# A change to a kernel

A Trainium2 kernel in raw Bass. Each change is traced through the code before it is run; then its result is given, and at the end why.

## The inputs

From the reference program:

~~~python
D_MODEL = 1024
BATCH = 1
SEQ = 1024
DEPTH = 1
DEC_BATCH = 8
DEC_SEQ = 4
PAST_LEN = 4096
PAGE_SIZE = 128
HEAD_DIM = 64
N_ATTN_HEADS = 8
N_MLSTM_HEADS = 4
N_HGRN_HEADS = 4
ATTN_WIDTH = N_ATTN_HEADS * HEAD_DIM
MLSTM_WIDTH = N_MLSTM_HEADS * HEAD_DIM
HGRN_WIDTH = N_HGRN_HEADS * HEAD_DIM
MIX_WIDTH = ATTN_WIDTH + MLSTM_WIDTH + HGRN_WIDTH
PROJ_SPLITS = (ATTN_WIDTH, ATTN_WIDTH, ATTN_WIDTH,
               MLSTM_WIDTH, MLSTM_WIDTH, MLSTM_WIDTH, MLSTM_WIDTH, N_MLSTM_HEADS, N_MLSTM_HEADS,
               HGRN_WIDTH, HGRN_WIDTH, HGRN_WIDTH, HGRN_WIDTH)
PROJ_WIDTH = 3 * ATTN_WIDTH + 4 * MLSTM_WIDTH + 2 * N_MLSTM_HEADS + 4 * HGRN_WIDTH
DILATED_PATTERNS = ((128, 1), (512, 4), (2048, 16))
MAX_WINDOW = 2048
QBLOCK = 128
N_REL_BUCKETS = 32
REL_MAX_DISTANCE = 2048
CONV_WIDTH = 4
MLSTM_CHUNK = 64
HGRN_CHUNK = 64
D_FF = 4 * D_MODEL
EPS = 1e-6
NEG_BIG = -1e30
kernel_name = 'hymba_dilated_mlstm_hgrn2_step'
~~~

The reference program's inputs, by name, type and shape:

~~~text
x_prompt: float32 [1, 1024, 1024]
x_sample: float32 [8, 4, 1024]
cache_attn_k: float32 [1, 8, 2048, 8, 64]
cache_attn_v: float32 [1, 8, 2048, 8, 64]
state_mlstm_conv: float32 [1, 8, 3, 512]
state_mlstm_C: float32 [1, 8, 4, 64, 64]
state_mlstm_n: float32 [1, 8, 4, 64]
state_mlstm_m: float32 [1, 8, 4]
state_hgrn_S: float32 [1, 8, 4, 64, 64]
rel_bias: float32 [32, 8]
g_mix: float32 [1, 1024]
w_in: float32 [1, 1024, 3592]
mlstm_gate_b: float32 [1, 2, 4]
mlstm_conv_w: float32 [1, 4, 512]
mlstm_norm_g: float32 [1, 256]
hgrn_lb_raw: float32 [1, 256]
hgrn_norm_g: float32 [1, 256]
w_out: float32 [1, 1024, 1024]
g_ffn: float32 [1, 1024]
w_up: float32 [1, 1024, 4096]
w_down: float32 [1, 4096, 1024]
g_final: float32 [1024]
~~~

## The kernel

This version passes the check below. Parts that the changes do not touch are left out, as marked.

~~~python
from contextlib import ExitStack
import numpy as np
import concourse.bass as bass
from concourse import mybir
ALU = mybir.AluOpType
ACT = mybir.ActivationFunctionType
AX = mybir.AxisListType
F32 = mybir.dt.float32
F32R = mybir.dt.float32r
F16 = mybir.dt.float16
P = 128
D = 1024
KD = D // P
S = 1024
NB, NT = 8, 4
NS = NB * NT
NTOK = S + NS
TG = NTOK // 3
H, E = 8, 64
HM = 4
NCH = S // P
NTILE = NCH + 1
# ... lines 23 to 27 left out
NLEV = 8
UW = 256
TOE = S + P - 1
NKEY = 4 * NFAR + 4 * P + NS
# ... lines 32 to 35 left out
def rows(i):
    return P if i < NCH else NS
def tile_tokens(i):
    return slice(i * P, i * P + rows(i))
def _bucket(dist):
    n = np.asarray(dist).astype(np.int32)
    scaled = np.log(np.maximum(n, 1) / 16) / np.log(2048 / 16)
# ... lines 43 to 101 left out
def program(nc, i_, o_):
    ctx = ExitStack()
    with ctx:
        def sb(name, shape):
            return ctx.enter_context(nc.sbuf_tensor(name, shape, F32))
        def sem(name):
            return ctx.enter_context(nc.semaphore(name))
        PS = ctx.enter_context(nc.psum_tensor("PS", [P, 8, 512], F32))
# ... lines 110 to 161 left out
        XH, XL = (place(n, at, 8448, F32R) for n, at in (("x_high", 30720), ("x_low", 39168)))
# ... lines 163 to 186 left out
        atts = view(R_atts, 0, a=4, s=NS)
# ... lines 188 to 193 left out
        mo = view(R_mo, 0, i=NTILE, n=256)
        hi = view(R_hi, 0, i=NTILE, n=256)
        hg = view(R_hg, 0, i=NTILE, n=256)
        ident = sb("ident", [P, P])
        gmix = sb("gmix", [P, KD])
        gffn = sb("gffn", [P, KD])
        gout = sb("gout", [P, KD])
# ... lines 201 to 205 left out
        stat = sb("stat", [P, 4, 12])
# ... lines 207 to 224 left out
        sumsq_ready, meansq_ready, rms_ready = sem("sumsq_ready"), sem("meansq_ready"), sem("rms_ready")
        xs_ready, xs_transposed = sem("xs_ready"), sem("xs_transposed")
        f_taken, f_high, f_split = sem("half_taken"), sem("half_high"), sem("half_split")
        chunk_high, chunk_split = sem("chunk_high"), sem("chunk_split")
# ... lines 229 to 244 left out
        def half(j, kk):
            return slice(4 * kk, 4 * kk + 4), tile_tokens(j)
        def last_tokens(i):
            return slice(i * P, (i + 1) * P) if i < NCH else slice(NTOK - P, NTOK)
        def product(pe, out, lhs, rhs, n):
            for k in range(n):
                (lh, ll), (rh, rl_) = lhs(k), rhs(k)
                pe.matmul(out, ll, rh, start=(k == 0), stop=False)
                pe.matmul(out, lh, rl_, start=False, stop=False)
                mm = pe.matmul(out, lh, rh, start=False, stop=(k == n - 1))
            return mm
        def product_by_columns(pe, out, terms):
            for n, (lhs, rhs) in enumerate(terms):
                w = rhs.shape[1] // 4
                for j in range(4):
                    mm = pe.matmul(out[32 * j:32 * j + 32], lhs, rhs[:, w * j:w * j + w],
                                   start=(n == 0), stop=(n == len(terms) - 1))
            return mm
# ... lines 263 to 418 left out
        W_CHUNKS = ([("g", None)] + [("t", c + n * P) for c in (MQ, MK, HQ, HF) for n in range(2)] +
# ... lines 420 to 422 left out
        NW = len(W_CHUNKS)
# ... lines 424 to 832 left out
        hrstd = sb("hrstd", [P, 2, NTILE, HM])
# ... lines 834 to 878 left out
        def d1_pe(pe, t):
# ... lines 880 to 901 left out
            def sums():
# ... lines 903 to 923 left out
                for h in range(HM):
                    mm = pe.matmul(PS[0:r, 6, h * (E + 1):(h + 1) * (E + 1)], Wm[0:r, h, 0:r], vm[0:r, c, h, :],
                                   start=True, stop=True)
                if c < NCH:
                    for a in range(2):
                        mm = pe.matmul(PS[:, 7, a * 130:(a + 1) * 130],
# ... lines 930 to 932 left out
            def sample_update(a):
# ... lines 934 to 936 left out
                for b in range(NB):
                    mm = pe.matmul(PS[:, 2 + b // 2, (b % 2) * 130:(b % 2 + 1) * 130],
# ... lines 939 to 955 left out
        def d1_dve(dve, t):
            def col(c, g, n):
                return gcol[0:rows(c), c, g, :].unsqueeze(2).to_broadcast([rows(c), HM, n])
            def weights(c):
# ... lines 960 to 971 left out
                if c == NCH:
                    dve.wait_ge(m_kd, c + 1)
                    for h in range(HM):
                        ins = dve.tensor_tensor(kdm[0:NS, :, h, :], kd[0:NS, h, :].unsqueeze(1).to_broadcast([NS, NB, E]),
# ... lines 976 to 981 left out
            def outputs(c):
                r = rows(c)
                dve.wait_ge(g2, c + 1)
                if c < NCH:
                    for a, h2, pt in halves():
                        ins = dve.scalar_tensor_tensor(Cst[pt, a, :], Cst[pt, a, :], glc[pt, a, c:c + 1],
# ... lines 988 to 1035 left out
        X = [view(r, 0, l=NX, a=2, t=P) for r in R_x]
# ... lines 1037 to 1058 left out
        def d2_gps(pool, u):
# ... lines 1060 to 1097 left out
            if u == 4 * NCH - 3:
                pool.wait_ge(h_prod, NTILE)
                pool.wait_ge(h_zero, 1)
                for a in range(2):
                    ins = pool.tensor_copy(masked_q(hqm_flat[a])[1],
# ... lines 1103 to 1134 left out
        def d2_dve(dve, u):
# ... lines 1136 to 1148 left out
            def state(c):
                dve.wait_ge(ho_psum, c + 1)
                for a, h2, pt in halves():
                    ins = dve.scalar_tensor_tensor(Sst[pt, a, :], Sst[pt, a, :], eb[pt, a, c % 3:c % 3 + 1],
# ... lines 1153 to 1172 left out
            if u >= 7 and u % 4 == 3:
                c = u // 4 - 1
                dve.wait_ge(ho_copied, c + 1)
                dve.tensor_reduce(hstat[0:rows(c), 1, c, :], osq[0:rows(c)], AX.X, ALU.add).then_inc(ho_taken, 1)
            if u == 38:
                for a in range(2):
                    dve.wait_ge(hu_psum, a + 1)
                    for h2 in range(2):
# ... lines 1181 to 1184 left out
                        dve.tensor_tensor(Sss[pt, :, a, :].rearrange("p (x y) e -> p x y e", y=4),
                                          tmpS[pt].rearrange("p (x y) e -> p x y e", y=4), upd, ALU.add).then_inc(h_upd, 1)
        def d2_pe(pe, u):
# ... lines 1188 to 1213 left out
            def apply(j):
# ... lines 1215 to 1230 left out
                if c < NCH:
                    mm = pe.matmul(o, X[c % 3][pt, NLEV - 1, a, 0:r], Sst[pt, a, :], start=False, stop=True)
                else:
                    pe.wait_ge(h_zero, 2)
                    for b in range(NB):
                        mm = pe.matmul(o, masked_q(hqm_flat[a])[0][pt, b, :], Sss[pt, b, a, :], start=False, stop=(b == NB - 1))
                mm.then_inc(inter_done, 1)
            def state(c):
                if c < NCH:
# ... lines 1240 to 1242 left out
                    for a in range(2):
                        mm = pe.matmul(PS[:, 7, 256 + a * P:256 + (a + 1) * P], kl[:, a * P:(a + 1) * P],
                                       hi[:, c, a * P:(a + 1) * P], start=True, stop=True)
                    mm.then_inc(ho_psum, 1)
                else:
                    pe.wait_ge(h_masked, 1)
                    for a in range(2):
                        for b in range(NB):
                            mm = pe.matmul(PS[:, 2 + 2 * a + b // 4, (b % 4) * P:(b % 4 + 1) * P], klm[0:NS, b, a * P:(a + 1) * P],
                                           hi[0:NS, c, a * P:(a + 1) * P], start=True, stop=True)
                        mm.then_inc(hu_psum, 1)
# ... lines 1254 to 1265 left out
        PT = [view(R_pt, n * S, k=NCH, q=P) for n in range(2)]
# ... lines 1267 to 1319 left out
        def phase_c_pe(pe):
            def scores(p):
# ... lines 1322 to 1325 left out
                for c in range(0, nk, 512):
                    for h2 in range(2):
                        part = slice(64 * h2, 64 * h2 + 64)
                        mm = pe.matmul(PS[:, 2 * h2 + c // 512, 0:min(512, nk - c)],
                                       aqk[part, hp, i * P:(i + 1) * P], aqk[part, 4 + hp, c:min(c + 512, nk)],
                                       start=True, stop=True)
                        if c + 512 >= nk:
                            mm.then_inc(s_psum, 1)
# ... lines 1334 to 1339 left out
            for n in range(2):
                mm = pe.matmul(PS[:, 4 + n, 0:NKEY // 2], rexp, keyrows[:, n * (NKEY // 2):(n + 1) * (NKEY // 2)],
                               start=True, stop=True)
            mm.then_inc(bkey_psum, 1)
            pe.wait_ge(bkey_ready, 2)
            for p in range(NP):
# ... lines 1346 to 1363 left out
                for k in range(i + 1):
                    for h2 in range(2):
                        mm = pe.matmul(PS[64 * h2:64 * h2 + 64, 6 + p % 2, 0:P], va[:, k, 2 * hp + h2, 0:E], PT[h2][:, k, :],
                                       start=(k == 0), stop=(k == i))
                mm.then_inc(o_psum, 1)
# ... lines 1369 to 1385 left out
        def phase_c_act(act):
# ... lines 1387 to 1395 left out
            for p in range(NP):
# ... lines 1397 to 1401 left out
                act.activation(mixa[:, hp, i * P:(i + 1) * P], PS[:, 6 + p % 2, 0:P], ACT.Copy).then_inc(o_taken, 1)
# ... lines 1403 to 1409 left out
        def phase_c_dve(dve):
            def biases(p):
# ... lines 1412 to 1419 left out
                for h2 in range(2):
# ... lines 1421 to 1423 left out
                    dve.tensor_tensor_reduce(PB[n % 6][:, 0:nk], scores, (GS[h2][:, 256 - nk:] if hp and i < 2 else G[h2][:, S - nk:]), -1.0, 3e38,
                                             ALU.add, ALU.min, negm[:, n % 6:n % 6 + 1]).then_inc(biased, 1)
# ... lines 1426 to 1434 left out
            for t in range(NT):
                pt = slice(32 * t, 32 * t + 32)
                ins = dve.tensor_copy(rexp[pt, :].rearrange("p (b h t) -> p b h t", b=4, h=H)[:, :, :, t],
                                      ra[pt, :].unsqueeze(1).to_broadcast([32, 4, H]))
            ins.then_inc(rexp_ready, 1)
# ... lines 1440 to 1444 left out
            for n in range(2):
                dve.tensor_tensor(R_bkey[n], PS[:, 4 + n, 0:NKEY // 2], keymask[:, n * (NKEY // 2):(n + 1) * (NKEY // 2)],
                                  ALU.add).then_inc(bkey_ready, 1)
# ... lines 1448 to 1455 left out
            for hp in range(4):
                for h2 in range(2):
                    pt = slice(64 * h2, 64 * h2 + 64)
                    ins = dve.tensor_copy(qblk[pt, hp, :, 2 * hp + h2, :], sample(aqk[pt, hp, :]))
            link("dve", dve, ins)
# ... lines 1461 to 1490 left out
        def phase_e_sync(sp):
# ... lines 1492 to 1495 left out
            load_chunks(sp, 0, KD)
# ... lines 1497 to 1510 left out
        def phase_e_pe(pe):
            for J in range(NJ + 1):
                if J < NJ:
                    g, k = J // NKT, J % NKT
                    for b in range(4):
# ... lines 1516 to 1519 left out
                        for a in range(4):
                            t = pe.transpose(PS[:, b, a * P:(a + 1) * P], cache[4 * g + b][:, k, a * P:(a + 1) * P],
                                             ident[:, :])
                        t.then_inc(kt_psum, 1)
                if J >= 1:
# ... lines 1525 to 1528 left out
                    for a in range(4):
                        for b in range(4):
                            mm = pe.matmul(PS[32 * b:32 * b + 32, bank, at_:at_ + P],
                                           qblk[:, a, 4 * g + b, :, :].rearrange("p h t -> p (h t)"),
                                           ktile[(J - 1) % 2][b][:, a, :], start=(a == 0), stop=(a == 3))
                    if k == NKT - 1:
                        for a in range(4):
                            mm = pe.matmul(PS[:, 5 + 2 * g, 3 * P:3 * P + NS],
                                           qblk[:, a, 4 * g:4 * g + 4, :, :].rearrange("p b h t -> p (b h t)"),
                                           knew[:, a, :], start=(a == 0), stop=(a == 3))
                    mm.then_inc(st_psum, 1)
            for g in range(2):
                pe.wait_ge(p_ready, g + 1)
                pe.wait_ge(st_taken, g + 1)
                for k in range(NKT + 1):
                    if k < NKT:
                        t = pe.transpose(PS[:, 4 + 2 * g + k // 4, (k % 4) * P:(k % 4 + 1) * P], pb[g][:, k * P:(k + 1) * P], ident[:, :])
                    else:
                        t = pe.transpose(PS[0:NS, 5 + 2 * g, 3 * P:4 * P], pb[g][:, k * P:NKEY], ident[:, :])
                t.then_inc(pk_psum, 1)
            for g in range(2):
# ... lines 1550 to 1553 left out
                for k in range(NKT + 1):
                    for b in range(4):
# ... lines 1556 to 1558 left out
                        else:
                            mm = pe.matmul(PS[32 * b:32 * b + 32, g, :], ptk[g][0:NS, k, 32 * b:32 * b + 32], vnew[0:NS, :],
                                           start=False, stop=True)
                mm.then_inc(ov_psum, 1)
                pe.wait_ge(ov_taken, g + 1)
                kt_copied(pe, NJ - 1, 2 + g)
                for a in range(4):
                    t = pe.transpose(PS[:, 2 + g, a * P:(a + 1) * P], eout[g][:, a * P:(a + 1) * P], ident[:, :])
# ... lines 1567 to 1572 left out
        def phase_e_act(act):
# ... lines 1574 to 1577 left out
            for J in range(NJ):
                for b in (0, 2):
                    take_kt(act, lambda o, s: act.activation(o, s, ACT.Copy), J, b)
# ... lines 1581 to 1583 left out
            for g in range(2):
                act.wait_ge(ov_psum, g + 1)
                act.activation(eout[g], PS[:, g, :], ACT.Copy).then_inc(ov_taken, 1)
        def phase_e_dve(dve):
            def scores(g):
                dve.wait_ge(st_psum, NKT * (g + 1))
                link("dve", dve, dve.tensor_copy(bkey[:, NKEY - NS:], bother[:, g, :]))
                dve.tensor_tensor_reduce(pb[g], PS[:, 4 + 2 * g:6 + 2 * g, :].rearrange("p a n -> p (a n)")[:, 0:NKEY], bkey,
                                         -1.0, 3e38, ALU.add, ALU.min, estat[:, g, 3:4]).then_inc(st_taken, 1)
# ... lines 1593 to 1603 left out
            for J in range(NJ):
                for b in (1, 3):
                    take_kt(dve, dve.tensor_copy, J, b)
                if J == 2:
                    dve.wait_ge(e_in, 112)
                    link("dve", dve, dve.tensor_tensor(bother, bother, bkey[:, NKEY - NS:].unsqueeze(1).to_broadcast([P, 2, NS]),
                                                       ALU.add))
# ... lines 1611 to 1618 left out
            for g in range(2):
                dve.wait_ge(eo_psum, g + 1)
                for h2 in range(2):
                    pt = slice(64 * h2, 64 * h2 + 64)
                    for a in range(4):
                        src = PS[pt, 2 + g, a * P:(a + 1) * P].rearrange("p (b h t) -> p b h t", b=4, t=NT)[:, :, 2 * a + h2, :]
                        dve.tensor_copy(atts[pt, a, 16 * g:16 * g + 16].rearrange("p (b t) -> p b t", t=NT), src)
        XH, XL = (view(x, 0, k=KD, t=NTOK) for x in (XH, XL))
        XHf = XH.bitcast(F32)
        x1 = view(R_x1, 0, i=NTILE, n=D)
        WOH = view(R_wo, 0, k=KD, n=D)
        def wo_low(k):
            return R_wo[:, 8192 + k * D:8192 + (k + 1) * D] if k < 4 else R_wo2[:, (k - 4) * D:(k - 3) * D]
        xr = view(R_xr, 0, k=KD, t=NS)
        tmp4, tmp4b = ([view(r, at + n * 512, k=4, t=P) for n in range(2)] for r, at in ((R_x1, NCH * D), (R_row, 0)))
        FB = 256
        NF = FB // P
# ... lines 1636 to 1640 left out
        CHUNKS = [(at(R_wo, k * D), wo_low(k), i_["w_out"][0, k * P:(k + 1) * P, :], at(R_x1, k * D))
                  for k in range(KD)]
        UP_CHUNKS, DOWN_CHUNKS = {}, {}
        for b in range(NBLK):
            UP_CHUNKS[b] = len(CHUNKS)
# ... lines 1646 to 1650 left out
            for f in range(NF):
                high = 2048 * f
                CHUNKS.append((at(R_down, high), at(R_down, high + 1024), wdn[NF * b + f],
# ... lines 1654 to 1657 left out
        def load_chunks(sp, first, last):
            for m in range(first, last):
                b, n = divmod(m - UP_CHUNKS[0], 4)
                if n < 2 and b >= 2:
                    sp.wait_ge(chunk_split, NW + m - 3)
                if n >= 2 and b >= 2:
                    sp.wait_ge(d_psum, ND * (b - 1))
                src = CHUNKS[m][2]
                dst = CHUNKS[m][3] if len(src.shape) == 2 else CHUNKS[m][3].rearrange("p (k n) -> p k n", k=src.shape[1])
                sp.dma_start(dst, src).then_inc(chunk_in[m % 8], 16)
        def chunk_high_part(act, m):
            act.wait_ge(chunk_in[m % 8], 16 * (m // 8 + 1))
            act.activation(CHUNKS[m][0], CHUNKS[m][3], ACT.Copy).then_inc(chunk_high, 1)
        def chunk_low_part(dve, m):
            dve.wait_ge(chunk_high, NW + m + 1)
            dve.tensor_tensor(CHUNKS[m][1], CHUNKS[m][3], CHUNKS[m][0].bitcast(F32), ALU.subtract).then_inc(chunk_split, 1)
        head_ms, head_rms, f_scaled, f_psum = sem("head_ms"), sem("head_rms"), sem("f_scaled"), sem("f_psum")
        PARTS = ((slice(0, P), slice(0, NCH)), (slice(0, NS), slice(NCH, NTILE)))
        def phase_f1_sync(sp):
            for i in range(NCH):
                sp.wait_ge(chunk_split, NW + i + 1)
# ... lines 1679 to 1756 stand in the diff
        token_psum = sem("token_psum")
# ... lines 1758 to 1794 stand in the diff
                    act.wait_ge(x1_ready, min(2 * i + 2, 2 * NCH + 1))
                    if i >= 2:
                        act.wait_ge(xs2_T, 2 * (i - 1))
                    n = D if i < NCH else 256
                    act.activation(xs2[i % 2][:, 0:n], x1[:, i, 0:n], ACT.Square, accum_out=stat[:, 0, i:i + 1]).then_inc(sumsq_ready, 1)
                    act.wait_ge(meansq_ready, NTILE + i + 1)
# ... lines 1801 to 1807 stand in the diff
                        act.activation(XH[:, ks, ts], tmp4b[kk][:, :, P - rows(j):], ACT.Copy).then_inc(f_high, 1)
                    if j in (2, 5):
                        chunk_high_part(act, UP_CHUNKS[0] + j // 3)
        def phase_f2_dve(dve):
            def normalise(i, sumsq, n):
                dve.wait_ge(sumsq_ready, NTILE + i + 1)
                if i == NCH:
                    dve.wait_ge(token_psum, 1)
                dve.tensor_scalar(stat[:, 1, i:i + 1], sumsq, 1.0 / D, EPS,
                                  ALU.mult, ALU.add).then_inc(meansq_ready, 1)
                dve.wait_ge(rms_ready, NTILE + i + 1)
                link("dve", dve, dve.reciprocal(stat[:, 3, i:i + 1], stat[:, 2, i:i + 1]))
                dve.tensor_scalar(xs2[i % 2][:, 0:n], x1[:, i, 0:n], stat[:, 3, i:i + 1], None,
                                  ALU.mult).then_inc(xs2_ready, 1)
            dve.wait_ge(x1_in, 16 * NCH)
            for i in range(NTILE + 2):
# ... lines 1824 to 1843 stand in the diff
                            src, gain, dst = PS[:, kk, 0:P], gffn[:, kk::2], tmp4b[kk][:, :, P - NS:]
                        r = rows(j)
# ... lines 1846 to 1852 stand in the diff
                    if j in (2, 5):
                        chunk_low_part(dve, UP_CHUNKS[0] + j // 3)
        up_w = [view(r, 0, c=2, s=2, k=4, n=FB) for r in R_up]
        down_w = view(R_down, 0, f=NF, s=2, d=D)
        UH, UL = (view(R_u, n * NF * NTOK, f=NF, t=NTOK) for n in range(2))
        UHf = UH.bitcast(F32)
        u_pos = [R_upos[:, n * TG:(n + 1) * TG] for n in range(2)]
        u_sq = [R_usq[:, n * TG:(n + 1) * TG] for n in range(2)]
        grow, sqj3 = R_row, R_junk
        NU = 3 * NF
        ur, ur_ready = view(R_ur, 0, f=NF, t=NS), sem("ur_ready")
        u_psum, u_relu, u_squared, u_high, u_split = (sem("u_psum"), sem("u_relu"), sem("u_squared"), sem("u_high"),
                                                      sem("u_split"))
        d_taken = sem("d_taken")
# ... lines 1867 to 1872 stand in the diff
                             i_["g_final"][256 * j:256 * j + 256].rearrange("(o d) -> o d", o=1).to_broadcast([NS, 256])).then_inc(x1_in, 16)
            load_chunks(sp, DOWN_CHUNKS[0], len(CHUNKS))
            for i in range(NTILE):
                sp.wait_ge(y_ready, i + 1)
                if i < NCH:
                    sp.dma_start(o_["y_p"][0, i * P:(i + 1) * P, :], x1[:, i, :]).then_inc(y_stored, 16)
                else:
                    for j in range(4):
# ... lines 1881 to 1897 stand in the diff
                    pe.wait_ge(u_split, (b + 1) * NU - 3 + (ts.stop - 1) // TG + 1)
                    if i == NCH:
                        j = b * ND + 2 * i
                        pe.wait_ge(d_taken, j - 3)
                        pe.wait_ge(ur_ready, NF * (b + 1))
                        product_by_columns(pe, PS[:, 4 + j % 4, 0:256], [(ur[:, f], R_raw[2 * (b % 2) + f]) for f in range(NF)])\
                            .then_inc(d_psum, 1)
                        continue
                    for n in range(2):
                        j = b * ND + 2 * i + n
                        if j >= 4:
                            pe.wait_ge(d_taken, j - 3)
                        ns = slice(n * 512, (n + 1) * 512)
                        product(pe, PS[:, 4 + j % 4, :], lambda f: (UH[:, f, ts], UL[:, f, ts]),
                                lambda f: (down_w[:, f, 0, ns], down_w[:, f, 1, ns]), NF).then_inc(d_psum, 1)
            pe.wait_ge(sumsq_ready, 3 * NTILE)
            pe.matmul(PS[:, 0, 0:1], token_sum, stat[:, 0, NCH:NTILE], start=True, stop=True).then_inc(token_psum, 1)
        def phase_g_act(act):
            for b in range(NBLK):
# ... lines 1917 to 1924 stand in the diff
                    act.activation(u_sq[U % 2], u_pos[U % 2], ACT.Square).then_inc(u_squared, 1)
                    act.wait_ge(u_squared, U + 1)
                    act.activation(UH[:, f, g * TG:(g + 1) * TG], u_sq[U % 2], ACT.Copy).then_inc(u_high, 1)
                    if g == 2:
                        act.activation(ur[:, f], u_sq[U % 2][:, TG - NS:TG], ACT.Copy).then_inc(ur_ready, 1)
                    if u in UP_AT:
                        chunk_high_part(act, DOWN_CHUNKS[b] + UP_AT[u])
                if b + 1 < NBLK:
                    for c in range(2):
                        chunk_high_part(act, UP_CHUNKS[b + 1] + c)
            act.wait_ge(u_psum, NU * NBLK)
            for i in range(NTILE):
                act.wait_ge(d_taken, min((NBLK - 1) * ND + 2 * i + 2, NBLK * ND))
                n = D if i < NCH else 256
                act.activation(sqj3[:, 0:n], x1[:, i, 0:n], ACT.Square, accum_out=stat[:, 0, i:i + 1]).then_inc(sumsq_ready, 1)
                act.wait_ge(meansq_ready, 2 * NTILE + i + 1)
                act.activation(stat[:, 2, i:i + 1], stat[:, 1, i:i + 1], ACT.Sqrt).then_inc(rms_ready, 1)
        def phase_g_dve(dve):
            def final(i):
                dve.wait_ge(sumsq_ready, 2 * NTILE + i + 1)
                if i == NCH:
                    dve.wait_ge(token_psum, 2)
                dve.tensor_scalar(stat[:, 1, i:i + 1], stat[:, 0, i:i + 1] if i < NCH else PS[:, 0, 0:1], 1.0 / D, EPS,
                                  ALU.mult, ALU.add).then_inc(meansq_ready, 1)
                dve.wait_ge(rms_ready, 2 * NTILE + i + 1)
                link("dve", dve, dve.reciprocal(stat[:, 3, i:i + 1], stat[:, 2, i:i + 1]))
# ... lines 1951 to 1957 stand in the diff
            dve.wait_ge(x1_in, 16 * 18)
            for b in range(NBLK):
                for u in range(NU):
                    U = b * NU + u
# ... lines 1962 to 1968 stand in the diff
                        chunk_low_part(dve, DOWN_CHUNKS[b] + UP_AT[u - 1])
                piece_low(b * NU + NU - 1)
                for m in range(ND):
                    i, n = m // 2, m % 2
                    j = b * ND + m
                    dve.wait_ge(d_psum, j + 1)
                    part, w = (x1[:, i, n * 512:(n + 1) * 512], 512) if i < NCH else (x1s, 256)
                    dve.tensor_tensor(part, part, PS[:, 4 + j % 4, 0:w], ALU.add).then_inc(d_taken, 1)
                    if b + 1 < NBLK and m in DOWN_AT:
                        chunk_low_part(dve, UP_CHUNKS[b + 1] + DOWN_AT[m])
                    if b == NBLK - 1 and i and (n or i == NCH):
                        final(i - 1)
            final(NTILE - 1)
        PHASES = {
            "sync": [phase_a_sync, phase_b_sync, phase_c_sync, phase_e_sync, phase_f1_sync, phase_f2_sync, phase_g_sync],
            "gps": [phase_a_gps, phase_b_gps, None, None, phase_f1_gps, None, None],
            "act": [phase_a_act, phase_b_act, phase_c_act, phase_e_act, phase_f1_act, phase_f2_act, phase_g_act],
            "dve": [phase_a_dve, phase_b_dve, phase_c_dve, phase_e_dve, phase_f1_dve, phase_f2_dve, phase_g_dve],
            "pe": [phase_a_pe, phase_b_pe, phase_c_pe, phase_e_pe, phase_f1_pe, phase_f2_pe, phase_g_pe],
        }
        def run(eng, name):
# ... lines 1990 to 1996 stand in the diff
            run(sp, "sync")
        @block.gpsimd
        def _(pool):
            run(pool, "gps")
        @block.scalar
        def _(act):
            run(act, "act")
        @block.vector
        def _(dve):
# ... lines 2006 to 2033 left out
~~~

## The check

Each version is built for the chip and then run in the instruction-level simulator with its race detector on. The run must end, and the outputs must be finite and agree with the reference within bounds. A version can fail by a data race, a semaphore race, a deadlock, NaN or inf, wrong values, a read of memory that it has not written, or a refusal by the build. The simulator fills memory that was never written with NaN and refuses most reads of bytes that still belong to an earlier tile. The race detector takes semaphore waits and drains, with what follows from them, as order. Queue order serves between TensorE's matmuls and transposes, except in the row-tile case below; on another engine it does not order a compute instruction's write after an earlier compute instruction's read, whatever the distance. It also counts as data races, when nothing orders them, two engines on one PSUM bank and 32-partition quadrant, reads included; two matmuls from different row tiles of one tiling mode into one bank and quadrant; and two Pool instructions in which different Q7 cores both read or both write the same 16 partitions, the cores being counted from each operand's start partition. A wait on an engine's compute instruction covers its earlier compute instructions. Most reads of SBUF or PSUM bytes last written under another tensor's name are refused, padding included.

## Change 1, to the kernel above

~~~diff
--- before.py
+++ after.py
@@ -1679,78 +1679,132 @@
                 sp.dma_start(x1[:, i, :], i_["x_prompt"][0, i * P:(i + 1) * P, :]).then_inc(x1_in, 16)
         def attended(j):
             return mixa[:, :, tile_tokens(j)] if j < NCH else atts
+        def after_f1(n):
+            return 2 * NTILE + n
+        def mix_order(j, kk):
+            return after_f1((2 * kk + j if j < 2 else 2 * j + kk) + 1)
         def phase_f1_act(act):
+            def mix_high(j, kk):
+                ks, ts = half(j, kk)
+                if kk:
+                    act.wait_ge(f_taken, after_f1(j + 1))
+                act.activation(XH[:, ks, ts], tmp4[j % 2] if kk else attended(j), ACT.Copy).then_inc(f_high, 1)
             for n, (pt, cs) in enumerate(PARTS):
                 act.wait_ge(head_ms, n + 1)
                 act.activation(hrstd[pt, :, cs, :], hstat[pt, :, cs, :], ACT.Sqrt).then_inc(head_rms, 1)
-            for j in range(NTILE):
-                if j < KD:
-                    chunk_high_part(act, j)
-                ks, ts = half(j, 0)
-                act.activation(XH[:, ks, ts], attended(j), ACT.Copy).then_inc(f_high, 1)
-            for j in range(NTILE):
-                ks, ts = half(j, 1)
-                act.wait_ge(f_taken, 2 * NTILE + j + 1)
-                act.activation(XH[:, ks, ts], tmp4[j % 2] if j < NCH else xr[:, 4:8], ACT.Copy).then_inc(f_high, 1)
+            for m in range(KD):
+                chunk_high_part(act, m)
+                if m < 2:
+                    mix_high(m, 0)
+                if m in (3, 5):
+                    mix_high(m // 2 - 1, 1)
+            for j in range(2, NCH):
+                for kk in range(2):
+                    mix_high(j, kk)
         def phase_f1_gps(pool):
-            for j in range(NTILE):
-                ks, ts = half(j, 0)
-                pool.wait_ge(f_high, 2 * NTILE + j + 1)
-                pool.tensor_tensor(XL[:, ks, ts], attended(j), XHf[:, ks, ts], ALU.subtract)
-            for j in range(NTILE):
-                ks, ts = half(j, 1)
-                pool.wait_ge(f_high, 3 * NTILE + j + 1)
-                pool.tensor_tensor(XL[:, ks, ts], tmp4[j % 2] if j < NCH else xr[:, 4:8], XHf[:, ks, ts], ALU.subtract)\
+            def mix_low(j, kk):
+                ks, ts = half(j, kk)
+                pool.wait_ge(f_high, mix_order(j, kk))
+                pool.tensor_tensor(XL[:, ks, ts], tmp4[j % 2] if kk else attended(j), XHf[:, ks, ts], ALU.subtract)\
                     .then_inc(f_split, 1)
+            for kk in range(2):
+                for j in range(2):
+                    mix_low(j, kk)
+            for j in range(2, NCH):
+                for kk in range(2):
+                    mix_low(j, kk)
         def phase_f1_dve(dve):
+            def scaled(i):
+                r = rows(i)
+                for w in range(2):
+                    part = (mo, hg)[w][0:r, i, :].rearrange("p (h e) -> p h e", e=E)
+                    ins = dve.tensor_tensor(part, part, hrstd[0:r, w, i, :].unsqueeze(2).to_broadcast([r, HM, E]), ALU.mult)
+                ins.then_inc(f_scaled, 1)
+            def with_gain(j):
+                dve.wait_ge(f_psum, j + 1)
+                if 2 <= j < NCH:
+                    dve.wait_ge(f_split, mix_order(j - 2, 1))
+                dst = tmp4[j % 2] if j < NCH else xr[:, 4:8]
+                dve.tensor_tensor(dst, PS[:, j % 2, :].rearrange("p (k t) -> p k t", t=P)[:, :, 0:rows(j)],
+                                  gout[:, 4:8].unsqueeze(2).to_broadcast([P, 4, rows(j)]), ALU.mult).then_inc(f_taken, 1)
             for pt, cs in PARTS:
                 dve.tensor_scalar(hstat[pt, :, cs, :], hstat[pt, :, cs, :], 1.0 / E, EPS, ALU.mult, ALU.add)\
                    .then_inc(head_ms, 1)
-            dve.tensor_copy(xr[:, 0:4], atts)
             for n, (pt, cs) in enumerate(PARTS):
                 dve.wait_ge(head_rms, n + 1)
                 link("dve", dve, dve.reciprocal(hrstd[pt, :, cs, :], hrstd[pt, :, cs, :]))
-            for i in range(NTILE + 2):
-                if i < NTILE:
-                    r = rows(i)
-                    for w in range(2):
-                        part = (mo, hg)[w][0:r, i, :].rearrange("p (h e) -> p h e", e=E)
-                        ins = dve.tensor_tensor(part, part, hrstd[0:r, w, i, :].unsqueeze(2).to_broadcast([r, HM, E]), ALU.mult)
-                    ins.then_inc(f_scaled, 1)
-                if i == 1:
-                    for m in range(KD):
-                        chunk_low_part(dve, m)
-                if i >= 2:
-                    j = i - 2
-                    dve.wait_ge(f_psum, j + 1)
-                    if j >= 2:
-                        dve.wait_ge(f_split, 2 * NTILE + j - 1)
-                    dve.tensor_tensor(tmp4[j % 2][:, :, 0:P] if j < NCH else xr[:, 4:8], PS[:, j % 2, :].rearrange("p (k t) -> p k t", t=P)[:, :, 0:rows(j)],
-                                      gout[:, 4:8].unsqueeze(2).to_broadcast([P, 4, rows(j)]), ALU.mult).then_inc(f_taken, 1)
+            scaled(0)
+            scaled(1)
+            chunk_low_part(dve, 0)
+            chunk_low_part(dve, 1)
+            with_gain(0)
+            chunk_low_part(dve, 2)
+            with_gain(1)
+            chunk_low_part(dve, 3)
+            scaled(2)
+            chunk_low_part(dve, 4)
+            scaled(3)
+            chunk_low_part(dve, 5)
+            chunk_low_part(dve, 6)
+            with_gain(2)
+            chunk_low_part(dve, 7)
+            with_gain(3)
+            for i in (4, 6):
+                scaled(i)
+                scaled(i + 1)
+                with_gain(i)
+                with_gain(i + 1)
+            scaled(NCH)
+            dve.tensor_copy(xr[:, 0:4], atts)
+            with_gain(NCH)
+        def f1_transposed(pe, i):
+            r = rows(i)
+            pe.wait_ge(f_scaled, i + 1)
+            if i >= 2:
+                pe.wait_ge(f_taken, after_f1(i - 1))
+            for k in range(4):
+                t = pe.transpose(PS[:, i % 2, k * P:k * P + r], (mo, hg)[k // 2][0:r, i, k % 2 * P:(k % 2 + 1) * P],
+                                 ident[0:r, 0:r])
+            t.then_inc(f_psum, 1)
         def phase_f1_pe(pe):
-            for i in range(NTILE):
-                r = rows(i)
-                pe.wait_ge(f_scaled, i + 1)
-                if i >= 2:
-                    pe.wait_ge(f_taken, 2 * NTILE + i - 1)
-                for k in range(4):
-                    t = pe.transpose(PS[:, i % 2, k * P:k * P + r], (mo, hg)[k // 2][0:r, i, k % 2 * P:(k % 2 + 1) * P],
-                                     ident[0:r, 0:r])
-                t.then_inc(f_psum, 1)
-                if i in (3, 6):
-                    output_projection(pe, i // 3 - 1)
+            f1_transposed(pe, 0)
+            f1_transposed(pe, 1)
+            for k in range(KD):
+                if k % 4 == 0:
+                    pe.wait_ge(f_split, mix_order(1, k // 4))
+                if k in (5, 6):
+                    f1_transposed(pe, k - 3)
+                pe.wait_ge(chunk_split, NW + k + 1)
+                for i in range(2):
+                    for n in range(2):
+                        projection_step(pe, i, n, k)
+            f1_transposed(pe, 4)
+            f1_transposed(pe, 5)
+            output_projection(pe, 2)
+        def op_bank(i, n):
+            return {0: 4, 1: 6, 2: 2}.get(i, 4 + 2 * ((i + 1) % 2)) + n
+        def projection_step(pe, i, n, k):
+            ts, ns = tile_tokens(i), slice(n * 512, (n + 1) * 512)
+            out = PS[:, op_bank(i, n), :]
+            pe.matmul(out, XL[:, k, ts], WOH[:, k, ns], start=(k == 0), stop=False)
+            pe.matmul(out, XH[:, k, ts], wo_low(k)[:, ns], start=False, stop=False)
+            mm = pe.matmul(out, XH[:, k, ts], WOH[:, k, ns], start=False, stop=(k == KD - 1))
+            if k == KD - 1:
+                mm.then_inc(op_psum, 1)
         def output_projection(pe, i):
-            pe.wait_ge(chunk_split, NW + KD)
-            pe.wait_ge(f_split, 2 * NTILE + i + 1)
-            ts = tile_tokens(i)
             if i == NCH:
-                product_by_columns(pe, PS[:, 4, 0:256], [(xr[:, k], w.bitcast(F32)) for k in range(KD) for w in (WOH[:, k], wo_low(k))])\
+                pe.wait_ge(f_taken, after_f1(NTILE))
+                product_by_columns(pe, PS[:, op_bank(i, 0), 0:256],
+                                   [(xr[:, k], w.bitcast(F32)) for k in range(KD) for w in (WOH[:, k], wo_low(k))])\
                     .then_inc(op_psum, 1)
                 return
+            pe.wait_ge(f_split, mix_order(i, 1))
             for n in range(2):
-                ns = slice(n * 512, (n + 1) * 512)
-                product(pe, PS[:, 4 + 2 * (i % 2) + n, :], lambda k: (XH[:, k, ts], XL[:, k, ts]),
-                        lambda k: (WOH[:, k, ns], wo_low(k)[:, ns]), KD).then_inc(op_psum, 1)
+                for k in range(KD):
+                    projection_step(pe, i, n, k)
+                if i == 2 and n == 0:
+                    for j in range(6, NTILE):
+                        f1_transposed(pe, j)
         xs2 = [R_xs2[:, n * D:(n + 1) * D] for n in range(2)]
         x1_in = sem("x1_in")
         x1s, g_sample, token_sum = x1[:, NCH, 0:256], x1[:, NCH, 256:512], x1[:, NCH, 512:640]
@@ -1758,37 +1812,54 @@
         op_psum, x1_ready, xs2_ready, xs2_T = sem("op_psum"), sem("x1_ready"), sem("xs2_ready"), sem("xs2_T")
         def phase_f2_sync(sp):
             sp.wait_ge(x1_in, 16 * NCH)
-            sp.wait_ge(op_psum, 6)
+            sp.wait_ge(f_taken, after_f1(NTILE))
+            sp.wait_ge(f_split, after_f1(2 * NCH))
             sp.dma_start(token_sum, const("c_token_sum")).then_inc(x1_in, 16)
             for j in range(4):
                 sp.dma_start(x1s[32 * j:32 * j + 32], i_["x_sample"].rearrange("b t d -> (b t) d")[:, 256 * j:256 * j + 256])\
                   .then_inc(x1_in, 16)
             load_chunks(sp, UP_CHUNKS[0], UP_CHUNKS[0] + 2)
+        F2 = 2 * NTILE + 2 * NCH
         def phase_f2_pe(pe):
-            pe.wait_ge(f_taken, 3 * NTILE)
-            pe.wait_ge(f_split, 3 * NTILE)
-            for i in range(2, NTILE + 2):
-                if i < NTILE:
+            def project(i):
+                if i < 5:
+                    pe.wait_ge(x1_ready, 2 * (i - 2))
+                else:
                     pe.wait_ge(x1_ready, 2 * (i - 1))
-                    output_projection(pe, i)
-                if i >= 2:
-                    j = i - 2
-                    pe.wait_ge(xs2_ready, j + 1)
-                    if j >= 2:
-                        pe.wait_ge(f_taken, 3 * NTILE + 2 * (j - 1))
-                    if j == NCH:
-                        for kk in range(2):
-                            pe.transpose(PS[:, kk, 0:P], xs2[0][:, kk * P:(kk + 1) * P], ident[:, :]).then_inc(xs2_T, 1)
-                        continue
-                    for k in range(KD):
-                        t = pe.transpose(PS[:, 2 * (j % 2) + k // 4, (k % 4) * P:(k % 4 + 1) * P],
-                                         xs2[j % 2][:, k * P:(k + 1) * P], ident[:, :])
-                        if k % 4 == 3:
-                            t.then_inc(xs2_T, 1)
-                if i == NCH:
-                    pe.wait_ge(x1_in, 16 * 13)
-                    pe.wait_ge(sumsq_ready, 2 * NTILE)
-                    pe.matmul(PS[:, 7, 0:1], token_sum, stat[:, 0, i:i + 1], start=True, stop=True).then_inc(token_psum, 1)
+                output_projection(pe, i)
+            def normalised_transposed(j):
+                pe.wait_ge(xs2_ready, j + 1)
+                if j < 2:
+                    pe.wait_ge(f_taken, 3 * NTILE)
+                    pe.wait_ge(x1_ready, 6 * j)
+                else:
+                    pe.wait_ge(f_taken, 3 * NTILE + 2 * (j - 1))
+                if j == NCH:
+                    for kk in range(2):
+                        pe.transpose(PS[:, kk, 0:P], xs2[0][:, kk * P:(kk + 1) * P], ident[:, :]).then_inc(xs2_T, 1)
+                    return
+                for k in range(KD):
+                    t = pe.transpose(PS[:, 2 * (j % 2) + k // 4, (k % 4) * P:(k % 4 + 1) * P],
+                                     xs2[j % 2][:, k * P:(k + 1) * P], ident[:, :])
+                    if k % 4 == 3:
+                        t.then_inc(xs2_T, 1)
+            project(3)
+            normalised_transposed(0)
+            project(4)
+            normalised_transposed(1)
+            project(5)
+            normalised_transposed(2)
+            normalised_transposed(3)
+            for i in (6, 7, 8):
+                project(i)
+                normalised_transposed(i - 2)
+            hidden_piece(pe, 0, 0)
+            pe.wait_ge(x1_in, 16 * 13)
+            pe.wait_ge(sumsq_ready, 2 * NTILE)
+            pe.matmul(PS[:, 7, 0:1], token_sum, stat[:, 0, NCH:NTILE], start=True, stop=True).then_inc(token_psum, 1)
+            normalised_transposed(NCH - 1)
+            hidden_piece(pe, 0, 1)
+            normalised_transposed(NCH)
         def phase_f2_act(act):
             for i in range(NTILE + 2):
                 if i < NTILE:
@@ -1801,7 +1872,7 @@
                     act.activation(stat[:, 2, i:i + 1], stat[:, 1, i:i + 1], ACT.Sqrt).then_inc(rms_ready, 1)
                 if i >= 2:
                     j = i - 2
-                    act.wait_ge(op_psum, min(2 * (j + 2), 2 * NCH + 1))
+                    act.wait_ge(op_psum, min(2 * (j + 1), 2 * NCH + 1))
                     for kk in range(2):
                         act.wait_ge(f_taken, 3 * NTILE + 2 * j + kk + 1)
                         ks, ts = half(j, kk) if j < NCH else (slice(kk, KD, 2), tile_tokens(j))
@@ -1824,20 +1895,20 @@
                 if i == NCH:
                     dve.wait_ge(x1_in, 16 * 13)
                     dve.wait_ge(op_psum, 2 * NCH + 1)
-                    dve.tensor_tensor(x1s, x1s, PS[:, 4, 0:256], ALU.add).then_inc(x1_ready, 1)
+                    dve.tensor_tensor(x1s, x1s, PS[:, op_bank(i, 0), 0:256], ALU.add).then_inc(x1_ready, 1)
                     normalise(i, PS[:, 7, 0:1], 256)
                 if i < NCH:
                     for n in range(2):
                         dve.wait_ge(op_psum, 2 * i + n + 1)
                         part = x1[:, i, n * 512:(n + 1) * 512]
-                        dve.tensor_tensor(part, part, PS[:, 4 + 2 * (i % 2) + n, :], ALU.add).then_inc(x1_ready, 1)
+                        dve.tensor_tensor(part, part, PS[:, op_bank(i, n), :], ALU.add).then_inc(x1_ready, 1)
                     normalise(i, stat[:, 0, i:i + 1], D)
                 if i >= 2:
                     j = i - 2
                     for kk in range(2):
                         dve.wait_ge(xs2_T, 2 * j + kk + 1)
                         if j:
-                            dve.wait_ge(f_split, 3 * NTILE + 2 * j - 1 + kk)
+                            dve.wait_ge(f_split, F2 + 2 * j - 1 + kk)
                         if j < NCH:
                             src, gain, dst = PS[:, 2 * (j % 2) + kk, :], gffn[:, 4 * kk:4 * kk + 4], tmp4b[kk]
                         else:
@@ -1846,7 +1917,7 @@
                         dve.tensor_tensor(dst, src.rearrange("p (k t) -> p k t", t=r), gain.unsqueeze(2).to_broadcast([P, 4, r]),
                                           ALU.mult).then_inc(f_taken, 1)
                     for kk in range(2):
-                        dve.wait_ge(f_high, 4 * NTILE + 2 * j + kk + 1)
+                        dve.wait_ge(f_high, F2 + 2 * j + kk + 1)
                         ks, ts = half(j, kk) if j < NCH else (slice(kk, KD, 2), tile_tokens(j))
                         dve.tensor_tensor(XL[:, ks, ts], tmp4b[kk][:, :, P - rows(j):], XHf[:, ks, ts], ALU.subtract)\
                            .then_inc(f_split, 1)
@@ -1867,6 +1938,8 @@
         y_ready, y_stored = sem("y_ready"), sem("y_stored")
         UP_AT, DOWN_AT = {0: 0, 2: 1}, {3: 0, 9: 1}
         def phase_g_sync(sp):
+            sp.wait_ge(op_psum, 2 * NCH + 1)
+            sp.wait_ge(f_split, F2 + 2 * NTILE)
             sp.dma_start(grow, i_["g_final"].rearrange("(o d) -> o d", o=1).to_broadcast([P, D])).then_inc(x1_in, 16)
             for j in range(4):
                 sp.dma_start(g_sample[32 * j:32 * j + 32],
@@ -1881,17 +1954,29 @@
                         sp.dma_start(o_["y_s"].rearrange("b t d -> (b t) d")[:, 256 * j:256 * j + 256],
                                      x1s[32 * j:32 * j + 32]).then_inc(y_stored, 16)
             sp.wait_ge(y_stored, 16 * (NCH + 4))
+        def piece(U):
+            u = U % NU
+            return (u % NF, u // NF) if U < NU else (u // 3, u % 3)
+        def u_bank(U):
+            return U + 4 if U < 2 else U % 4
+        def hidden_piece(pe, b, u):
+            U = b * NU + u
+            f, g = piece(U)
+            if U < 2:
+                pe.wait_ge(chunk_split, NW + UP_CHUNKS[0] + 2)
+                pe.wait_ge(x1_ready, 2 * NCH)
+            if U < NU:
+                pe.wait_ge(f_split, F2 + (6, 12, 2 * NTILE)[g])
+            if U >= 4:
+                pe.wait_ge(u_relu, U - 3)
+            fs, ts = slice(f * P, (f + 1) * P), slice(g * TG, (g + 1) * TG)
+            product(pe, PS[:, u_bank(U), 0:TG], lambda k: (up_w[b % 2][:, k // 4, 0, k % 4, fs], up_w[b % 2][:, k // 4, 1, k % 4, fs]),
+                    lambda k: (XH[:, k, ts], XL[:, k, ts]), KD).then_inc(u_psum, 1)
         def phase_g_pe(pe):
             for b in range(NBLK):
                 pe.wait_ge(chunk_split, NW + UP_CHUNKS[b] + 2)
-                for u in range(NU):
-                    f, g = u // 3, u % 3
-                    U = b * NU + u
-                    if U >= 4:
-                        pe.wait_ge(u_relu, U - 3)
-                    fs, ts = slice(f * P, (f + 1) * P), slice(g * TG, (g + 1) * TG)
-                    product(pe, PS[:, U % 4, 0:TG], lambda k: (up_w[b % 2][:, k // 4, 0, k % 4, fs], up_w[b % 2][:, k // 4, 1, k % 4, fs]),
-                            lambda k: (XH[:, k, ts], XL[:, k, ts]), KD).then_inc(u_psum, 1)
+                for u in range(0 if b else 2, NU):
+                    hidden_piece(pe, b, u)
                 pe.wait_ge(chunk_split, NW + DOWN_CHUNKS[b] + NF)
                 for i in range(NTILE):
                     ts = tile_tokens(i)
@@ -1917,8 +2002,8 @@
                 if b:
                     act.wait_ge(d_psum, ND * b)
                 for u in range(NU):
-                    f, g = u // 3, u % 3
                     U = b * NU + u
+                    f, g = piece(U)
                     act.wait_ge(u_relu, U + 1)
                     if U >= 2:
                         act.wait_ge(u_split, U - 1)
@@ -1951,7 +2036,7 @@
                 y, gain = (x1[:, i, :], grow) if i < NCH else (x1s, g_sample)
                 dve.scalar_tensor_tensor(y, y, stat[:, 3, i:i + 1], gain, ALU.mult, ALU.mult).then_inc(y_ready, 1)
             def piece_low(U):
-                f, g = U % NU // 3, U % 3
+                f, g = piece(U)
                 dve.wait_ge(u_high, U + 1)
                 dve.tensor_tensor(UL[:, f, g * TG:(g + 1) * TG], u_sq[U % 2], UHf[:, f, g * TG:(g + 1) * TG],
                                   ALU.subtract).then_inc(u_split, 1)
@@ -1962,7 +2047,7 @@
                     dve.wait_ge(u_psum, U + 1)
                     if U >= 2:
                         dve.wait_ge(u_squared, U - 1)
-                    dve.tensor_scalar(u_pos[U % 2], PS[:, U % 4, 0:TG], 0.0, None, ALU.max).then_inc(u_relu, 1)
+                    dve.tensor_scalar(u_pos[U % 2], PS[:, u_bank(U), 0:TG], 0.0, None, ALU.max).then_inc(u_relu, 1)
                     if u:
                         piece_low(U - 1)
                     if u - 1 in UP_AT:
@@ -1990,7 +2075,7 @@
             for n, f in enumerate(PHASES[name]):
                 if f is not None:
                     f(eng)
-                if n != 4:
+                if n not in (4, 5):
                     barrier(eng, name)
         @block.sync
         def _(sp):
~~~

### Trace

1. Hunks in order.
- F1: `after_f1`, `mix_order`; XH/XL halves of tiles 0..7 only, `tmp4`, `xr`, PS banks 0/1; `f_high`, `f_split`, `f_taken`, `f_scaled`, `f_psum`. Projection of tiles 0 and 1 interleaved over k, banks by `op_bank`.
- F2 sync: `op_psum` 6 replaced by `f_taken`/`f_split` waits.
- F2 PE: new order, `hidden_piece(pe, 0, 0)` and `(0, 1)` moved in, base `F2`.
- F2 ACT: `op_psum` wait `2 * (j + 1)`. F2 DVE: `op_bank`, `F2` bases.
- G sync: two new waits. G PE/ACT/DVE: `piece`, `u_bank`, the loop starts at u=2 in block 0.
- `run`: the barrier after phase index 5 (F2) is gone.

2. F1 counts. The base is 2*NTILE = 18. ACT emits halves (0,0),(1,0), then (0,1) at m=3 and (1,1) at m=5, then pairs for j=2..7. `mix_order` gives 19, 20, 21, 22, then 23 for (2,0), and 34 for (7,1). Pool follows the same order. That is 16 increments, so `F2` = 18+16 = 34 agrees. `with_gain` runs 0..8 in order, so `f_taken` ends at 27 = 3*NTILE.

3. Can `tmp4[j % 2]` be overwritten too soon? `with_gain(j)` waits for `mix_order(j - 2, 1)`, which is Pool's subtract, itself behind ACT's copy through `f_high`. For j=2 that is 21, for j=7 it is 32. That closes it. The tile-8 operand `xr` is covered by `after_f1(NTILE)` = 27, since `with_gain(NCH)` follows the `atts` copy on DVE.

4. Does F1 deadlock? At k=4 PE needs `f_split` 22, which needs ACT m=5 and `f_taken` 20 from `with_gain(1)`. PE's `f1_transposed(2)` at k=5 needs `f_scaled` 3 and `f_taken` 19. DVE has done chunk low parts 0..6 before blocking in `with_gain(2)`, so PE reaches k=5 and then k=6 (`chunk_split` NW+7). Low part 7 follows `with_gain(2)`. Transposes 6..8 lie inside tile 2's projection and need `f_taken` 23, 24, 25, given by gains 4, 5, 6. No cycle.

5. Projection banks: tiles 0, 1, 2 use 4/5, 6/7, 2/3; tile 3 uses 4/5, tile 4 uses 6/7, tile 5 uses 4/5, tile 6 uses 6/7, tile 7 uses 4/5, tile 8 uses 6. `project(3)` waits `x1_ready` 2 (tile 0 read), `project(4)` 4, `project(5)` 8 (through tile 3), `project(8)` 14 (through tile 6). `normalised_transposed(1)` in 2/3 waits `x1_ready` 6, so tile 2 has been read. The tile 0/1 groups kept open across k lie in four separate banks, so no `start` clears another group. These close.

6. F2 deadlock. `hidden_piece(pe, 0, 0)` needs `x1_ready` 16, `chunk_split` for both up chunks and `f_split` 40. DVE at i=7 gives `x1_ready` 16, and at j=5 the second chunk; its inputs (transpose 5, `op_psum` 16) precede on PE. The token matmul then needs `sumsq_ready` 18; ACT's i=8 needs `xs2_T` 14, from `normalised_transposed(6)`, already issued. It progresses. ACT overwriting XH tile j waits `op_psum` 2(j+1), which covers tile j's own products.

7. Pieces. NF=2, NU=6, TG=352. U=0,1 are g=0; U=2,3 are g=1; U=4,5 are g=2. Token ends 352, 704, 1056 need tiles through 2, 5, 8, so `f_split` F2+6, +12, +18 cover the data of XH and XL. The down products' waits of 4, 5, 6 on `u_split` remain sufficient for the new order. `u_bank` is 4, 5, 2, 3, 0, 1, then 2, 3 and so on. Banks 4/5 for U=0,1 are free by `x1_ready` 16. Down j=0,1 reuse them only after `u_split` 4.

8. With no barrier after F2, is bank 2 free for U=2? Its last writer is `normalised_transposed(7)`: `PS[:, 2 * (j % 2) + k // 4, ...]` gives banks 2 and 3. DVE reads them in iteration i=9 with `src = PS[:, 2 * (j % 2) + kk, :]`, raising `f_taken` to 42 and 43 (27+14 after j=6 is 41).
PE issues, in order: transpose 7, `hidden_piece(0, 1)`, `normalised_transposed(8)`, then in G `hidden_piece(0, 2)`.
- `normalised_transposed(8)` waits `xs2_ready` 9 and `f_taken` 3*9+2*7 = 41, meaning tiles 0..6 taken, not tile 7.
- `phase_g_pe` waits `chunk_split` NW+UP_CHUNKS[0]+2, met by DVE at j=5.
- `hidden_piece(0, 2)` has U=2, so neither the `U < 2` nor the `U >= 4` wait applies; its only wait is `f_split` F2+12 = 46, tiles 0..5.
None reaches DVE's tile-7 reads.

9. Could another earlier wait imply them? `sumsq_ready` 18 comes from ACT's i=8 Square, before its j=6 work. `x1_ready` 16 comes from DVE i=7. `f_taken` 41 comes at DVE i=8, j=6; afterwards DVE still waits `f_high`, does two subtracts, and only then takes tile 7. So PE's first U=2 matmul, `start=True` into bank 2, is unordered with the read and likely precedes it. U=3 does the same to bank 3 against the `kk=1` read. The Trainium skill's PSUM page says two engines in one bank and quadrant at once is a collision, and all four quadrants are shared here. The removed `barrier` after index 5 was what stood between them.

10. The rest of the removed barrier. G sync waits `op_psum` 17 and `f_split` F2+18 = 52 before `grow` lands over `tmp4b`, so ACT's and DVE's `tmp4b` reads are over. DVE in G waits `x1_in` 16*18, behind that, before writing `u_pos`; ACT writes `u_sq` only behind `u_relu`. U=4,5 in banks 0/1 wait `u_relu` 1 and 2, which DVE raises after all its F2 reads. So only U=2 and U=3 are bare.

11. Weighing: no refusal or deadlock shows in the printed lines. The first fault met is PE's `hidden_piece(0, 2)` writing bank 2 while DVE's reads of tile 7's transposes are unordered. Wrong values would follow if the overwrite won, but the race detector should report the conflict first. The forecast is a data race on PSUM banks 2 and 3.

Verdict before the run: it fails with a data race (chance of passing: 5 in 100).

### Result

The version failed with a semaphore race.

~~~text
SemaphoreRace: DVE (I-4690) increments semaphore 112:half_split from 34 to 35 and is not ordered after SP (I-457)'s wait for it >= 34, which can be met by Pool (I-1033) (incremented it to 31), Pool (I-1035) (incremented it to 32), Pool (I-1037) (incremented it to 33), Pool (I-1039) (incremented it to 34) and also by Pool (I-1033) (incremented it to 31), Pool (I-1035) (incremented it to 32), Pool (I-1037) (incremented it to 33) and this update: on hardware the wait may pass after either.
~~~

## Trying a fix

`half_split` is `f_split`. SP's wait is `after_f1(2 * NCH)` = 18+16 = 34 in `phase_f2_sync`; Pool's last subtract, `mix_low(7, 1)`, makes 34. DVE's first F2 subtract also increments: its `f_high` wait of 35 follows ACT's copies, not Pool's subtracts, and `if j:` skips the `f_split` wait. Removing PE's opening `f_split` wait from `phase_f2_pe` exposed this.

The same increment can stand in for Pool's in `project(4)` to `project(7)`, which wait for 28 to 34. DVE must observe Pool's 34 before adding; one wait there serves all these waiters. Without `if j:`, j=0 waits for 33, then 34, before either subtract.

Separately, steps 8 and 9 hold: U=2 and U=3 need `f_taken` 42 and 43.

~~~diff
--- before.py
+++ after.py
@@ -1908,6 +1908,5 @@
                     for kk in range(2):
                         dve.wait_ge(xs2_T, 2 * j + kk + 1)
-                        if j:
-                            dve.wait_ge(f_split, F2 + 2 * j - 1 + kk)
+                        dve.wait_ge(f_split, F2 + 2 * j - 1 + kk)
                         if j < NCH:
                             src, gain, dst = PS[:, 2 * (j % 2) + kk, :], gffn[:, 4 * kk:4 * kk + 4], tmp4b[kk]
@@ -1966,4 +1965,6 @@
                 pe.wait_ge(chunk_split, NW + UP_CHUNKS[0] + 2)
                 pe.wait_ge(x1_ready, 2 * NCH)
+            if 2 <= U < 4:
+                pe.wait_ge(f_taken, 3 * NTILE + 2 * NCH + U - 3)
             if U < NU:
                 pe.wait_ge(f_split, F2 + (6, 12, 2 * NTILE)[g])
~~~

Every DVE increment of `f_split` now follows Pool's sixteen, so no earlier count can be met by it. Pool's finish needs only F1 work of ACT and DVE, already issued, so the wait closes no cycle. The PE waits of 42 and 43 follow transpose 7 and the token matmul, on which DVE depends, so they can be met. The remaining risk is the removed barrier: left-out buffer placements may hide another overlap. Chance of passing: 77 in 100.

The patched version passed the check.

The pass confirms that both added waits suffice together in the simulator; the patched version was not run on a chip. The patch cures the reported race, but no run tested either hunk alone. Of DVE's two tile-0 gains, the first now waits for 33 and may still overlap Pool's last subtract; the second waits for 34. A semaphore for DVE's subtracts alone, with the waits recounted, would also remove this race. "Pool's finish needs only F1 work of ACT and DVE" is false: `with_gain` needs PE's `f1_transposed`. Those transposes stand before PE's F2 work, so the wait still closes no cycle.

The sentence on `project(4)` to `project(7)` is false too. DVE's first increment follows its wait for 30 in `with_gain(7)`, so the waits for 28 and 30 were safe. `project(6)` and `project(7)` first wait for `x1_ready` 10 and 12, which DVE raises after its wait for `f_split` 36 at j=1, when Pool has reached 34. Of these waits only SP's was exposed.

## Why change 1 failed

An increment that a wait did not count, and that can stand in for one that it counted, must be ordered after that wait or after the increments it counted. DVE's was after neither; its last look at Pool was `with_gain(7)`, at 30. Before, every DVE increment in F2 came behind PE's removed wait.

A chip could be harmed: `token_sum` lies inside `tmp4[1]`, which Pool may still be reading for tile 7. No run shows that damage.

The trace in hindsight. Step 2's counts are right, but it stopped short. It counted 16 Pool increments, found that `F2` = 34 "agrees", and never asked whether DVE's first `.then_inc(f_split, 1)` comes after Pool's sixteenth. The removed `pe.wait_ge(f_split, 3 * NTILE)` stood in the diff, and the waits of `with_gain(7)` (30) and `project(3)` (26) leave Pool's last four subtracts uncovered.

Step 3 gave a wrong number: for j=7 `with_gain` waits `mix_order(5, 1)`, which is 30 and not 32. The `tmp4` argument survives, since 30 is the tile-5 subtract, but the slip hid half of the gap. Step 7's count holds: with only two increments of its own made, DVE waits at j=1, kk=1 for `f_split` 36, so Pool must have reached 34 before DVE's third increment, and 40 does mean all of Pool's and six of DVE's. Step 10 traced what the missing barrier after F2 exposed, but not the missing one after F1, and step 1 passed over SP's new wait as a plain replacement.

The pair in steps 8 and 9 is unordered in the failing version, though the run reported another fault and none reported this one. The patched version orders it with `pe.wait_ge(f_taken, 3 * NTILE + 2 * NCH + U - 3)`, which is 42 for U=2 and 43 for U=3. Step 11 was wrong to call this pair the first fault met: the run stopped on the semaphore race.

To carry over. When a change touches the order around a semaphore that two engines increment, check for each wait that every increment it does not count, and that can stand in for one that it counts, is ordered after that wait or after the increments that it counts, not only that the totals agree.
